# A change to a kernel

A Trainium2 kernel in Tile. Each change is traced through the code before it is run; then its result is given, and at the end why.

## The inputs

From the reference program:

~~~python
D_MODEL = 2048
BATCH = 1
SEQ = 512
DEPTH = 2
N_MIXERS = 2
N_NSA_LAYERS = (DEPTH + N_MIXERS - 1) // N_MIXERS
N_HGRN_LAYERS = DEPTH // N_MIXERS
RMS_EPS = 1e-6
NEG = -1e30
BIG = 1e30
NSA_HEADS = 16
NSA_KV_GROUPS = 4
NSA_HEAD_DIM = 128
NSA_REP = NSA_HEADS // NSA_KV_GROUPS
CMP_BLOCK = 32
CMP_STRIDE = 16
CMP_HIDDEN = NSA_HEAD_DIM
SEL_BLOCK = 64
SEL_TOPK = 16
WINDOW = 512
Q_BLOCK = 128
SEL_Q_CHUNK = 16
ROPE_THETA = 500000.0
ROPE_DIM = NSA_HEAD_DIM // 4
NSA_KVW = NSA_KV_GROUPS * NSA_HEAD_DIM
NSA_IN = NSA_HEADS * NSA_HEAD_DIM + 6 * NSA_KVW + 3 * NSA_HEADS + NSA_HEADS * NSA_HEAD_DIM
HGRN_HEADS = 16
HGRN_F_DIM = 128
HGRN_I_DIM = D_MODEL // HGRN_HEADS
HGRN_CHUNK = 32
HGRN_IN = 2 * HGRN_HEADS * HGRN_F_DIM + 2 * HGRN_HEADS * HGRN_I_DIM
kernel_name = "nsa_hgrn2_interleaved_hybrid"
_drawn_inputs = setup_inputs
def setup_inputs(seed: int = 0) -> dict:
    key = jax.random.key(seed)
    ks = jax.random.split(key, 20)
    f32 = jnp.float32
    D, d, l = D_MODEL, NSA_HEAD_DIM, CMP_BLOCK
    offset = jax.random.randint(ks[0], (BATCH,), 0, 4096, dtype=jnp.int32)
    positions = offset[:, None] + jnp.arange(SEQ, dtype=jnp.int32)[None, :]
    return {
        "x": jax.random.normal(ks[1], (BATCH, SEQ, D), f32),
        "positions": positions,
        "norm_w": 1.0 + 0.01 * jax.random.normal(ks[2], (DEPTH, D), f32),
        "final_norm_w": 1.0 + 0.01 * jax.random.normal(ks[3], (D,), f32),
        "nsa_w_in": jax.random.normal(ks[4], (N_NSA_LAYERS, D, NSA_IN), f32) * D ** -0.5,
        "nsa_ck_pos": 0.02 * jax.random.normal(ks[5], (N_NSA_LAYERS, l, d), f32),
        "nsa_ck_w1": jax.random.normal(ks[6], (N_NSA_LAYERS, l, d, CMP_HIDDEN), f32) * (l * d) ** -0.5,
        "nsa_ck_w2": jax.random.normal(ks[7], (N_NSA_LAYERS, CMP_HIDDEN, d), f32) * CMP_HIDDEN ** -0.5,
        "nsa_cv_pos": 0.02 * jax.random.normal(ks[8], (N_NSA_LAYERS, l, d), f32),
        "nsa_cv_w1": jax.random.normal(ks[9], (N_NSA_LAYERS, l, d, CMP_HIDDEN), f32) * (l * d) ** -0.5,
        "nsa_cv_w2": jax.random.normal(ks[10], (N_NSA_LAYERS, CMP_HIDDEN, d), f32) * CMP_HIDDEN ** -0.5,
        "nsa_w_out": jax.random.normal(ks[11], (N_NSA_LAYERS, NSA_HEADS * d, D), f32) * (NSA_HEADS * d) ** -0.5,
        "hgrn_w_in": jax.random.normal(ks[12], (N_HGRN_LAYERS, D, HGRN_IN), f32) * D ** -0.5,
        "hgrn_lb_logits": jax.random.normal(ks[13], (N_HGRN_LAYERS, HGRN_HEADS * HGRN_F_DIM), f32),
        "hgrn_gnorm_w": 1.0 + 0.01 * jax.random.normal(ks[14], (N_HGRN_LAYERS, HGRN_I_DIM), f32),
        "hgrn_w_out": jax.random.normal(ks[15], (N_HGRN_LAYERS, HGRN_HEADS * HGRN_I_DIM, D), f32) * (HGRN_HEADS * HGRN_I_DIM) ** -0.5,
    }
def setup_inputs(seed=0):
    import zlib
    import numpy as np
    out = dict(_drawn_inputs(seed))
    spreads = {}
    factors = {'norm_w': 7.409,
     'final_norm_w': 34.64,
     'nsa_ck_pos': 8.0,
     'nsa_cv_pos': 36.403,
     'hgrn_gnorm_w': 63.072}
    for name, (base, spread) in spreads.items():
        noise = np.random.default_rng([zlib.crc32(name.encode()), seed]).standard_normal(out[name].shape)
        drawn = base * np.exp(spread * noise) if base else spread * noise
        out[name] = __import__('jax').numpy.asarray(drawn.astype(out[name].dtype))
    for name, factor in factors.items():
        out[name] = (out[name] * factor).astype(out[name].dtype)
    return out
~~~

## The kernel

This version passes the check below. Parts that the changes do not touch are left out, as marked.

~~~python
import math
from contextlib import ExitStack
import numpy as np
import concourse.bass as bass
import concourse.tile as tile
from concourse import mybir
F32 = mybir.dt.float32
F32R = mybir.dt.float32r
U8 = mybir.dt.uint8
BF16 = mybir.dt.bfloat16
I32 = mybir.dt.int32
AF = mybir.ActivationFunctionType
ALU = mybir.AluOpType
PSUM = bass.MemoryType.PSUM
S = 512
D = 2048
NT = S // 128
KT = D // 128
EPS = 1e-6
NEG = -1e30
HD = 128
GROUPS = 4
REP = 4
N_HEADS = 16
NCMP = 31
CSTRIDE = 16
CBLOCK = 32
NSA_Q, NSA_KC, NSA_VC, NSA_KS, NSA_VS, NSA_KW, NSA_VW, NSA_GL, NSA_Z = (
    0, 2048, 2560, 3072, 3584, 4096, 4608, 5120, 5168)
HG_Q, HG_F, HG_I, HG_Z = 0, 2048, 4096, 6144
INV_FREQ = [1.0, 0.44036659598350525, 0.1939227432012558, 0.08539710193872452, 0.03760603070259094,
# ... lines 32 to 34 left out
def two_pi_parts(bits=12, n=3):
    out, rest = [], 2 * math.pi
    for _ in range(n):
        e = math.floor(math.log2(abs(rest))) + 1 - bits
        p = math.floor(rest / 2.0 ** e) * 2.0 ** e
        out.append(p)
        rest -= p
    return out
class Trunk:
    def __init__(self, ctx, tc, aps):
        self.tc, self.nc, self.ctx = tc, tc.nc, ctx
        self.__dict__.update(aps)
        pool = lambda name, bufs, **k: ctx.enter_context(tc.tile_pool(name=name, bufs=bufs, **k))
        self.consts = pool("consts", 1)
        self.wpool = pool("weights", 3)
        self.work = pool("work", 2)
        self.pproj = pool("pproj", 2, space=PSUM)
        self.ptr = pool("ptr", 2, space=PSUM)
        self.flip = 0
        self.ss = {}
        self.og = {}
    def copy(self, out, in_):
        self.flip ^= 1
        if self.flip:
            self.nc.scalar.copy(out, in_)
        else:
            self.nc.vector.tensor_copy(out, in_)
    def split(self, x, hi, lo, on_pool=False):
        self.nc.scalar.copy(hi, x)
        eng = self.nc.gpsimd if on_pool else self.nc.vector
        eng.tensor_tensor(out=lo, in0=x, in1=hi.bitcast(F32), op=ALU.subtract)
    def load_split(self, ap, shape, tags=("whi", "wlo"), share=False):
        raw = self.wpool.tile(shape, F32, name="raw", tag="raw")
        self.nc.sync.dma_start(raw, ap)
        parts, step = [], 512 // shape[2]
        for k0 in range(0, shape[1], step):
            n = min(step, shape[1] - k0)
            hi = self.wpool.tile([128, n, shape[2]], F32R, name=tags[0], tag=tags[0], bufs=4)
            lo = self.wpool.tile([128, n, shape[2]], F32R, name=tags[1], tag=tags[1], bufs=4)
            self.split(raw[:, k0:k0 + n, :], hi, lo, share and k0)
            parts += [(hi[:, k, :], lo[:, k, :]) for k in range(n)]
        return parts
    def proj(self, w, c0):
        acc = self.pproj.tile([128, S], F32, name="acc", tag="acc")
        for c in range(2):
            src = w[c * 1024:(c + 1) * 1024, c0:c0 + 128].rearrange("(k p) n -> p k n", p=128)
            for k, (hi, lo) in enumerate(self.load_split(src, [128, 8, 128])):
                kt = c * 8 + k
                first, last = kt == 0, kt == KT - 1
                self.nc.tensor.matmul(acc, hi, self.hhi[:, kt, :], start=first, stop=False)
                self.nc.tensor.matmul(acc, hi, self.hlo[:, kt, :], start=False, stop=False)
                self.nc.tensor.matmul(acc, lo, self.hhi[:, kt, :], start=False, stop=last)
        return acc
    def proj_pair(self, w, ca, cb):
        mm = self.nc.tensor.matmul
        units = []
        for c0, tags in ((ca, ("whi", "wlo")), (cb, ("ohi", "olo"))):
            parts = []
            for c in range(2):
                src = w[c * 1024:(c + 1) * 1024, c0:c0 + 128].rearrange("(k p) n -> p k n", p=128)
                parts += self.load_split(src, [128, 8, 128], tags)
            units.append((self.pproj.tile([128, S], F32, name="acc", tag="acc"), parts))
        for half in range(2):
            ts = slice(half * 256, (half + 1) * 256)
            for acc, parts in units:
                for kt, (hi, lo) in enumerate(parts):
                    mm(acc[:, ts], hi, self.hhi[:, kt, ts], start=kt == 0, stop=False)
                    mm(acc[:, ts], hi, self.hlo[:, kt, ts], start=False, stop=False)
                    mm(acc[:, ts], lo, self.hhi[:, kt, ts], start=False, stop=kt == KT - 1)
        return units[0][0], units[1][0]
    def out_proj(self, w, h0, og):
        nc = self.nc
        n = len(og)
        for e in range(4):
            es = slice(e * 512, (e + 1) * 512)
            src = w[h0 * 128:(h0 + n) * 128, es].rearrange("(k p) n -> p k n", p=128)
            parts = []
            for k0 in range(n - 2, -1, -2):
                parts = self.load_split(src[:, k0:k0 + 2], [128, 2, 512]) + parts
            for t in range(NT):
                ts = slice(t * 128, (t + 1) * 128)
                acc = self.pproj.tile([128, S], F32, name="acc", tag="acc")
                for k in range(n - 1, -1, -1):
                    (hi, lo), (ohi, olo) = parts[k], (o[:, ts] for o in og[k])
                    nc.tensor.matmul(acc, ohi, hi, start=k == n - 1, stop=False)
                    nc.tensor.matmul(acc, ohi, lo, start=False, stop=False)
                    nc.tensor.matmul(acc, olo, hi, start=False, stop=k == 0)
                xs = self.x_sb[t][:, es]
                nc.vector.tensor_tensor(out=xs, in0=acc, in1=xs, op=ALU.add)
    def out_proj_half(self, w, h0, og, tiles, then):
        nc = self.nc
        n = len(og)
        for e in range(8):
            es = slice(e * 256, (e + 1) * 256)
            src = w[h0 * 128:(h0 + n) * 128, es].rearrange("(k p) n -> p k n", p=128)
            parts = self.load_split(src, [128, n, 256], share=True)
            for t0 in tiles[::2]:
                acc = self.pproj.tile([128, S], F32, name="acc", tag="acc").rearrange("p (t n) -> p t n", t=2)
                for t in range(2):
                    ts = slice((t0 + t) * 128, (t0 + t + 1) * 128)
                    for k, (hi, lo) in enumerate(parts):
                        ohi, olo = (o[:, ts] for o in og[k])
                        nc.tensor.matmul(acc[:, t, :], ohi, hi, start=k == 0, stop=False)
                        nc.tensor.matmul(acc[:, t, :], ohi, lo, start=False, stop=False)
                        nc.tensor.matmul(acc[:, t, :], olo, hi, start=False, stop=k == n - 1)
                xs = self.x_all[:, t0:t0 + 2, es]
                nc.vector.tensor_tensor(out=xs, in0=acc, in1=xs, op=ALU.add)
                if e % 2:
                    then(t0, e // 2)
                    then(t0 + 1, e // 2)
    def transpose4(self, src, dst):
        p = self.ptr.tile([128, 4, 128], F32, name="pt", tag="pt")
        for j in range(4):
            self.nc.tensor.transpose(p[:, j, :], src[:, j * 128:(j + 1) * 128], self.ident)
        self.copy(dst, p)
    def rows_to_cols(self, pool, rows, n, dst):
        t = pool.tile([32, 128], F32, name="rows", tag="rows")
        self.nc.sync.dma_start(t[:n], rows)
        self.flip_rows(t[:n], n, dst)
    def flip_rows(self, t, n, dst):
        p = self.ptr.tile([128, 4, 128], F32, name="pt", tag="pt")
        self.nc.tensor.transpose(p[:, 0, :n], t, self.ident[:n, :n])
        self.nc.vector.tensor_copy(dst, p[:, 0, :n])
    def setup(self, ncon):
        self.ncon = ncon
        with self.tc.tile_pool(name="setuptmp", bufs=1) as tmp:
            self._setup(tmp)
            self.rope_tables()
    def _setup(self, tmp):
        nc, consts = self.nc, self.consts
        self.x_all = consts.tile([128, NT, D], F32, name="x_all")
        self.x_sb = [self.x_all[:, t, :] for t in range(NT)]
        rows = tmp.tile([2 * KT, 128], F32, name="nwrows")
        pos = self.positions
        self.pos_i = tmp.tile([32, S], I32, name="pos_i")
# ... lines 170 to 178 left out
        self.hhi = consts.tile([128, KT, S], F32R, name="hhi")
        self.hlo = consts.tile([128, KT, S], F32R, name="hlo")
        self.eps = consts.tile([128, 1], F32, name="eps")
        nc.vector.memset(self.eps, EPS)
        warm = tmp.tile([128, 1], F32, name="warm")
        nc.scalar.activation(warm, self.eps, AF.Sqrt)
        pj = self.pj = tmp.tile([128, 128], F32, name="pj")
        nc.gpsimd.iota(pj, pattern=[[-1, 128]], base=0, channel_multiplier=1,
                       allow_small_or_imprecise_dtypes=True)
        self.ident = consts.tile([128, 128], F32, name="ident")
        nc.vector.tensor_scalar(self.ident, pj, 0.0, None, op0=ALU.is_equal)
        self.causal = self.ncon.tile([128, S], F32, name="causal")
        nc.vector.memset(self.causal[:, :384], 0.0)
        nc.vector.tensor_scalar(self.causal[:, 384:], pj, 0.0, NEG, op0=ALU.is_lt, op1=ALU.mult)
        self.cmask = self.ncon.tile([128, NT, 32], F32, name="cmask")
        nc.gpsimd.iota(self.cmask, pattern=[[128, NT], [-CSTRIDE, 32]], base=-(CBLOCK - 1),
                       channel_multiplier=1, allow_small_or_imprecise_dtypes=True)
        nc.vector.tensor_scalar(self.cmask, self.cmask, 0.0, NEG, op0=ALU.is_lt, op1=ALU.mult)
        self.nw = consts.tile([128, 2 * KT], F32, name="nw")
        self.flip_rows(rows, 2 * KT, self.nw)
        for t in range(NT):
            for c in range(4):
                self.square_sum(t, c, tmp if t < 2 and c % 2 else None)
            self.norm(0, t, tmp)
    def rope_tables(self):
        with self.tc.tile_pool(name="ropetmp", bufs=2) as work:
            self._rope_tables(work)
    def _rope_tables(self, work):
        nc, consts = self.nc, self.consts
        R = 32
        rt = lambda name, tag="rope_b": work.tile([R, S], F32, name=name, tag=tag)
        row = work.tile([R, 16], F32, name="invrow", tag="small_a")
        for j, v in enumerate(INV_FREQ):
            nc.vector.memset(row[:, j:j + 1], v)
        pick = work.tile([R, 16], F32, name="pick", tag="small_b")
        pick2 = work.tile([R, 16], F32, name="pick2", tag="small_b")
        nc.vector.tensor_scalar(pick, self.pj[:R, :16], 0.0, None, op0=ALU.is_equal)
        nc.vector.tensor_scalar(pick2, self.pj[:R, :16], 16.0, None, op0=ALU.is_equal)
        nc.vector.tensor_tensor(out=pick, in0=pick, in1=pick2, op=ALU.add)
        nc.vector.tensor_tensor(out=pick, in0=pick, in1=row, op=ALU.mult)
        inv = work.tile([R, 1], F32, name="inv", tag="small_c")
        nc.vector.tensor_reduce(inv, pick, axis=mybir.AxisListType.X, op=ALU.add)
        sgn = work.tile([R, 1], F32, name="sgn", tag="small_d")
        nc.vector.tensor_scalar(sgn, self.pj[:R, 15:16], 0.0, None, op0=ALU.is_gt)
        nc.vector.tensor_scalar(sgn, sgn, 2.0, -1.0, op0=ALU.mult, op1=ALU.add)
        self.rt = self.ncon.tile([96, S], F32, name="rt")
        r = rt("r", "rope_d")
        nc.gpsimd.tensor_copy(r, self.pos_i)
        nc.gpsimd.tensor_scalar(r, r, inv, None, op0=ALU.mult)
        magic = 1.5 * 2.0 ** 23
        n = rt("n", "rope_e")
        nc.gpsimd.tensor_scalar(n, r, 1.0 / (2 * math.pi), magic, op0=ALU.mult, op1=ALU.add)
        nc.gpsimd.tensor_scalar(n, n, -magic, None, op0=ALU.add)
        nh = rt("nh", "rope_c")
        nc.gpsimd.tensor_scalar(nh, n, 1.0 / 2048, magic, op0=ALU.mult, op1=ALU.add)
        nc.gpsimd.tensor_scalar(nh, nh, -magic, 2048.0, op0=ALU.add, op1=ALU.mult)
        nc.gpsimd.tensor_tensor(out=n, in0=n, in1=nh, op=ALU.subtract)
        for c in two_pi_parts():
            for part in (nh, n):
                w = rt("w")
                nc.gpsimd.tensor_scalar(w, part, -c, None, op0=ALU.mult)
                nc.gpsimd.tensor_tensor(out=r, in0=r, in1=w, op=ALU.add)
        lim = 3.1415925
        nc.gpsimd.tensor_scalar(r, r, -lim, lim, op0=ALU.max, op1=ALU.min)
        ra = rt("ra")
        nc.vector.scalar_tensor_tensor(ra, r, -1.0, r, op0=ALU.mult, op1=ALU.max)
        half_pi = work.tile([R, 1], F32, name="half_pi", tag="small_e")
        nc.vector.memset(half_pi, math.pi / 2)
        nc.scalar.activation(self.rt[:32], ra, AF.Sin, scale=-1.0, bias=half_pi)
        nc.scalar.activation(self.rt[32:64], r, AF.Sin, scale=sgn)
    def square_sum(self, t, c, on_dve=None):
        if c == 0:
            self.ss[t] = self.work.tile([128, 4], F32, name="ss", tag="ss", bufs=4)
        xs, acc = self.x_sb[t][:, c * 512:(c + 1) * 512], self.ss[t][:, c:c + 1]
        junk = (on_dve or self.work).tile([128, S], BF16, name="junk", tag="junk", bufs=1)
        if on_dve:
            self.nc.vector.tensor_tensor_reduce(out=junk, in0=xs, in1=xs, scale=1.0, scalar=0.0,
                                                op0=ALU.mult, op1=ALU.add, accum_out=acc)
        else:
            self.nc.scalar.activation(junk, xs, AF.Square, accum_out=acc)
    def rstd_of(self, t):
        nc, work = self.nc, self.work
        rs = work.tile([128, 1], F32, name="rs", tag="rs")
        nc.vector.tensor_reduce(rs, self.ss[t], axis=mybir.AxisListType.X, op=ALU.add)
        nc.scalar.activation(rs, rs, AF.Sqrt, scale=1.0 / D, bias=self.eps)
        nc.vector.reciprocal(rs, rs)
        return rs
    def norm(self, layer, t, scale_on_pe=None, pool=None):
        nc, work = self.nc, self.work
        rs = self.rstd_of(t)
        ts = slice(t * 128, (t + 1) * 128)
        if scale_on_pe:
            diag = scale_on_pe.tile([128, 128], F32, name="diag", tag="diag", bufs=2)
            nc.vector.tensor_scalar(diag, self.ident, rs, None, op0=ALU.mult)
        for c in range(4):
            xs = self.x_sb[t][:, c * 512:(c + 1) * 512]
            p = self.ptr.tile([128, 4, 128], F32, name="pt", tag="pt")
            if scale_on_pe:
                for j in range(4):
                    nc.tensor.matmul(p[:, j, :], xs[:, j * 128:(j + 1) * 128], diag, start=True, stop=True)
            else:
                xn = pool.tile([128, S], F32, name="xn", tag="po"[c % 2])
                if c % 2:
                    nc.vector.tensor_scalar(xn, xs, rs, None, op0=ALU.mult)
                else:
                    nc.scalar.activation(xn, xs, AF.Copy, scale=rs)
                for j in range(4):
                    nc.tensor.transpose(p[:, j, :], xn[:, j * 128:(j + 1) * 128], self.ident)
            w = self.nw[:, layer * KT + c * 4:layer * KT + c * 4 + 4]
            y = work.tile([128, 4, 128], F32, name="y", tag="tmp", bufs=3)
            nc.vector.tensor_tensor(out=y, in0=p, in1=w[:, :, None].to_broadcast([128, 4, 128]), op=ALU.mult)
            self.split(y, self.hhi[:, c * 4:(c + 1) * 4, ts], self.hlo[:, c * 4:(c + 1) * 4, ts])
    def load_final_norm(self, pool, tags):
        fw = self.final_norm_w
        self.fw = []
        for c, tag in enumerate(tags):
            t = pool.tile([128, S], F32, name="fw", tag=tag)
            self.nc.sync.dma_start(t, bass.AP(tensor=fw.tensor, offset=fw.offset + c * S, ap=[[0, 128], [1, S]]))
            self.fw.append(t)
    def last_out_proj(self, w, h0, og, out):
        nc = self.nc
        n = len(og)
        src = w[h0 * 128:(h0 + n) * 128, :].rearrange("(k p) n -> p k n", p=128)
        for e in range(4):
            raw = self.wpool.tile([128, n, 512], F32, name="raw", tag="raw")
            nc.sync.dma_start(raw, src[:, :, e * 512:(e + 1) * 512])
            self.split(raw, self.hhi[:, e * n:(e + 1) * n, :], self.hlo[:, e * n:(e + 1) * n, :])
        for t in range(NT):
            ts = slice(t * 128, (t + 1) * 128)
            for e in range(4):
                acc = self.pproj.tile([128, S], F32, name="acc", tag="acc")
                for k in reversed(range(n)):
                    hi, lo = self.hhi[:, e * n + k, :], self.hlo[:, e * n + k, :]
                    ohi, olo = (o[:, ts] for o in og[k])
                    nc.tensor.matmul(acc, ohi, hi, start=k == n - 1, stop=False)
                    nc.tensor.matmul(acc, ohi, lo, start=False, stop=False)
                    nc.tensor.matmul(acc, olo, hi, start=False, stop=k == 0)
                xs = self.x_sb[t][:, e * 512:(e + 1) * 512]
                nc.vector.tensor_tensor(out=xs, in0=acc, in1=xs, op=ALU.add)
                self.square_sum(t, e)
                if e < 2:
                    nc.gpsimd.tensor_tensor(out=xs, in0=xs, in1=self.fw[e], op=ALU.mult)
                if e == 0 and t:
                    self.final_norm(t - 1, out)
        self.final_norm(NT - 1, out)
    def final_norm(self, t, out):
        nc = self.nc
        rs = self.rstd_of(t)
        for e in (2, 0, 3, 1):
            es = slice(e * 512, (e + 1) * 512)
            xs = self.x_sb[t][:, es]
            if e >= 2:
                nc.vector.scalar_tensor_tensor(xs, xs, rs, self.fw[e], op0=ALU.mult, op1=ALU.mult)
            else:
                nc.scalar.activation(xs, xs, AF.Copy, scale=rs)
            nc.sync.dma_start(out[0, t * 128:(t + 1) * 128, es], xs)
    def rope(self, acc, q):
        nc = self.nc
        nc.scalar.copy(q, acc)
        sw = self.work.tile([64, S], F32, name="sw", tag="sw", bufs=1)
        nc.vector.stream_shuffle(sw[32:], q[:32], [(i + 16) % 32 for i in range(32)])
        nc.vector.tensor_tensor(out=sw[:32], in0=sw[32:], in1=self.rt[32:64], op=ALU.mult)
        nc.vector.tensor_tensor(out=q[:32], in0=q[:32], in1=self.rt[:32], op=ALU.mult)
        nc.vector.tensor_tensor(out=q[:32], in0=q[:32], in1=sw[:32], op=ALU.add)
    def values(self, w, c0, tag):
        acc = self.proj(w, c0)
        vt = self.work.tile([128, S], F32, name="vt", tag="tmp", bufs=3)
        self.copy(vt, acc)
        p = self.ptr.tile([128, 4, 128], F32, name="pt", tag="pt")
        for j in range(NT):
            self.nc.tensor.transpose(p[:, j, :], vt[:, j * 128:(j + 1) * 128], self.ident)
        v = [self.att.tile([128, NT, 128], F32R, name=tag + n, tag=tag + n, bufs=1) for n in ("hi", "lo")]
        self.split(p, *v)
        return v
    def compress(self, cpool, w_in, c0, pos, w1, w2, rotate):
        nc, work = self.nc, self.work
        post = cpool.tile([128, CBLOCK], F32, name="post", tag="post")
        self.rows_to_cols(cpool, pos, CBLOCK, post)
        blk = [cpool.tile([128, 16, GROUPS, 32], F32, name=f"blk{i}", tag=f"blk{i}") for i in range(2)]
        accs = [lambda g=g: self.proj(w_in, c0 + g * 128) for g in range(GROUPS)]
        if rotate:
            pair = self.proj_pair(w_in, c0, c0 + 128)
            accs[:2] = [lambda: pair[0], lambda: pair[1]]
        for g in range(GROUPS):
            acc = accs[g]()
            kr = work.tile([128, S], F32, name="kr", tag="tmp", bufs=3)
            if rotate:
                self.rope(acc, kr)
            else:
                nc.scalar.copy(kr, acc)
            for i in range(2):
                nc.vector.tensor_tensor(
                    out=blk[i][:, :, g, :], in0=kr.rearrange("p (n l) -> p l n", l=16),
                    in1=post[:, i * 16:(i + 1) * 16, None].to_broadcast([128, 16, 32]), op=ALU.add)
        if rotate:
            self.gates(w_in)
        acc = self.pproj.tile([128, S], F32, name="acc", tag="acc")
        hid = acc[:, :GROUPS * NCMP].rearrange("p (g n) -> p g n", g=GROUPS)
        for c in range(4):
            raw = self.wpool.tile([128, 8, 128], F32, name="raw", tag="raw")
            nc.sync.dma_start(raw, w1[c * 8:(c + 1) * 8].rearrange("l d h -> d l h"))
            for k in range(8):
                l = c * 8 + k
                mv = blk[l // 16][:, l % 16, :, l // 16:l // 16 + NCMP]
                nc.tensor.matmul(hid, raw[:, k, :], mv, start=l == 0, stop=l == CBLOCK - 1)
        h = cpool.tile([128, GROUPS, 32], F32, name="hid", tag="hid")
        nc.vector.memset(h[:, :, NCMP:], 0.0)
        nc.scalar.activation(h[:, :, :NCMP], hid, AF.Silu)
        w2t = cpool.tile([128, 128], F32, name="w2t", tag="w2t")
        nc.sync.dma_start(w2t, w2)
        return h, w2t
    def gates(self, w_in):
        nc = self.nc
        acc = self.proj(w_in, NSA_GL)
        gs = self.work.tile([128, S], F32, name="gs", tag="tmp", bufs=3)
        nc.scalar.activation(gs[:48], acc[:48], AF.Sigmoid)
        p = self.ptr.tile([128, 4, 128], F32, name="pt", tag="pt")
        for j in range(NT):
            nc.tensor.transpose(p[:, j, :48], gs[:48, j * 128:(j + 1) * 128], self.ident[:48, :48])
        nc.vector.tensor_copy(self.gate, p[:, :, :48])
    def nsa(self):
        nc, work, consts, tc = self.nc, self.work, self.consts, self.tc
        w_in, w_out = self.nsa_w_in[0], self.nsa_w_out[0]
        self.kcmp = self.ncon.tile([128, GROUPS, 32], F32, name="kcmp")
        self.vcmp = self.rt[64:].rearrange("p (g e) -> p g e", g=GROUPS)
        self.gate = self.ncon.tile([128, NT, 48], F32, name="gate")
        with tc.tile_pool(name="cmp", bufs=1) as cpool:
            h, w2t = self.compress(cpool, w_in, NSA_KC, self.nsa_ck_pos[0], self.nsa_ck_w1[0],
                                   self.nsa_ck_w2[0], True)
            p = self.ptr.tile([128, 4, 128], F32, name="pt", tag="pt")
            nc.tensor.matmul(p[:, 0, :], w2t, h.rearrange("p g n -> p (g n)"), start=True, stop=True)
            nc.vector.tensor_copy(self.kcmp.rearrange("p g n -> p (g n)"), p[:, 0, :])
            h, w2t = self.compress(cpool, w_in, NSA_VC, self.nsa_cv_pos[0], self.nsa_cv_w1[0],
                                   self.nsa_cv_w2[0], False)
            p = self.ptr.tile([128, 4, 128], F32, name="pt", tag="pt")
            for g in range(GROUPS):
                nc.tensor.matmul(p[64:96, g, :], h[:, g, :], w2t, start=True, stop=True)
            nc.vector.tensor_copy(self.vcmp, p[64:96])
            self.lower_bounds(cpool)
        with ExitStack() as es:
            self.att = es.enter_context(tc.tile_pool(name="att", bufs=2))
            self.psc = es.enter_context(tc.tile_pool(name="psc", bufs=1, space=PSUM))
            self.pov = es.enter_context(tc.tile_pool(name="pov", bufs=1, space=PSUM))
            waiting = []
            for g in range(GROUPS):
                keys = [self.att.tile([128, 32 + 2 * S], F32R, name=n, tag=n, bufs=1) for n in ("khi", "klo")]
                self.split(self.kcmp[:, g, :], keys[0][:, :32], keys[1][:, :32])
                for b, c0 in enumerate((NSA_KS, NSA_KW)):
                    acc = self.proj(w_in, c0 + g * 128)
                    k = work.tile([128, S], F32, name="kr", tag="tmp", bufs=3)
                    self.rope(acc, k)
                    hi, lo = (x[:, 32:].rearrange("p (j b s) -> p b j s", b=2, s=128)[:, b] for x in keys)
                    self.split(k.rearrange("p (j s) -> p j s", s=128), hi, lo)
                vals = [self.values(w_in, NSA_VS + g * 128, "vs"), self.values(w_in, NSA_VW + g * 128, "vw")]
                for r in range(0, REP, 2):
                    h = g * REP + r
                    q = [self.query(w_in, h), self.query(w_in, h + 1)]
                    gates = lambda: [self.gate_z(w_in, *waiting.pop(0)) for _ in range(len(waiting))]
                    ov = self.attention(h, g, q, keys, vals, gates)
                    waiting = [(h, ov[0]), (h + 1, ov[1])]
                    if g < GROUPS - 1:
                        gates()
                    self.out_group(w_out, h)
            for h, ov in waiting:
                self.gate_z(w_in, h, ov)
            last = [self.og.pop(h) for h in range(12, 16)]
            for tiles in ((0, 1), (2, 3)):
                self.out_proj_half(w_out, 12, last, tiles, self.square_sum)
                for t in tiles:
                    self.norm(1, t, pool=self.att)
    def query(self, w_in, h):
        acc = self.proj(w_in, NSA_Q + h * 128)
        qr = self.work.tile([128, S], F32, name="qr", tag="tmp", bufs=3)
        self.rope(acc, qr)
        q = [self.att.tile([128, S], F32R, name=n, tag=n) for n in ("qhi", "qlo")]
        self.split(qr, *q)
        return q
    def gate_z(self, w_in, h, ov):
        nc, work = self.nc, self.work
        acc = self.proj(w_in, NSA_Z + h * 128)
        z = work.tile([128, S], F32, name="zs", tag="tmp", bufs=3)
        nc.scalar.activation(z, acc, AF.Silu)
        nc.vector.tensor_tensor(out=z, in0=ov, in1=z, op=ALU.mult)
        self.og[h] = self.split_o(z)
    def out_group(self, w_out, h):
        if h % 4 == 0 and h:
            self.out_proj(w_out, h - 4, [self.og.pop(i) for i in range(h - 4, h)])
    def attention(self, h, g, q, keys, vals, midway):
        nc, att = self.nc, self.att
        o = []
        order = (3, 1, 2, 0)
        ps = [self.weights(h + r, order[0], q[r], keys) for r in range(2)]
        for step, i in enumerate(order):
            n = (i + 1) * 128
            p2 = ps
            if step < NT - 1:
                ps = [self.weights(h + r, order[step + 1], q[r], keys) for r in range(2)]
            if step % 2 == 0:
                ov = self.pov.tile([128, 2, 2, 128], F32, name="ov", tag="ov")
            out = ov[:, :, i // 2, :]
            pc = self.ptr.tile([128, 4, 128], F32, name="pt", tag="pt")
            for r in range(2):
                nc.tensor.transpose(pc[:96, r, :], p2[r][:, 2 * n - 64:2 * n + 32], self.ident)
            pcs = att.tile([96, 2, 128], F32, name="pcs", tag="pcs", bufs=1)
            self.copy(pcs[64:], pc[64:96, :2, :])
            nc.tensor.matmul(out, self.vcmp[:, g, :], pcs[64:], start=True, stop=False)
            nb = 2 * (i + 1)
            for b0 in range(0, nb, 2):
                pt = self.ptr.tile([128, 2, 2, 128], F32, name="pt", tag="pt")
                for j in range(2):
                    c = (b0 + j) * 128
                    for r in range(2):
                        nc.tensor.transpose(pt[:, j, r, :], p2[r][:, c:c + 128], self.ident)
                phi, plo = (att.tile([128, 2, 2, 128], F32R, name=t, tag=t) for t in ("phi", "plo"))
                self.split(pt, phi, plo)
                for j in range(2):
                    b, s = divmod(b0 + j, i + 1)
                    vhi, vlo = (x[:, s, :] for x in vals[b])
                    nc.tensor.matmul(out, vhi, phi[:, j], start=False, stop=False)
                    nc.tensor.matmul(out, vlo, phi[:, j], start=False, stop=False)
                    nc.tensor.matmul(out, vhi, plo[:, j], start=False, stop=b0 + j == nb - 1)
            if step % 2:
                if step == 1:
                    midway()
                    o = [att.tile([128, S], F32, name="o", tag="o") for _ in range(2)]
                for r in range(2):
                    dst = o[r].rearrange("p (t two s) -> p t two s", two=2, s=128)[:, :, i % 2, :]
                    self.copy(dst, ov[:, r])
        return o
    def weights(self, h, i, q, keys):
        nc, att = self.nc, self.att
        scale = -(HD ** -0.5)
        n = (i + 1) * 128
        qhi, qlo = (x[:, i * 128:(i + 1) * 128] for x in q)
        sc = self.psc.tile([128, 3 * S], F32, name="sc", tag="sc")
        off = S - 288
        for k0 in (0, 288, 800):
            k1 = min(k0 + (288 if k0 == 0 else S), 32 + 2 * n)
            if k0 < k1:
                dst = sc[:, off + k0:off + k1]
                nc.tensor.matmul(dst, qhi, keys[0][:, k0:k1], start=True, stop=False)
                nc.tensor.matmul(dst, qhi, keys[1][:, k0:k1], start=False, stop=False)
                nc.tensor.matmul(dst, qlo, keys[0][:, k0:k1], start=False, stop=True)
        p = att.tile([128, 32 + (2 * S if i > 1 else S)], F32, name="p", tag="p" if i > 1 else "ps")
        nm = att.tile([128, 3], F32, name="nm", tag="nm", bufs=4)
        sm = att.tile([128, 3], F32, name="sm", tag="sm", bufs=4)
        wt = att.tile([128, 3], F32, name="wt", tag="wt", bufs=4)
        cols = [(2 * n, 2 * n + 32), (0, n), (n, 2 * n)]
        tiles = lambda x: x.rearrange("p (j s) -> p j s", s=128)
        pairs = sc[:, off + 32:].rearrange("p (j b s) -> p b j s", b=2, s=128)
        causal = tiles(self.causal[:, S - n:])
        for b in (1, 2, 0):
            a, e = cols[b]
            if b:
                out, src, mask = tiles(p[:, a:e]), pairs[:, b - 1, :i + 1], causal
            else:
                out, src, mask = p[:, a:e], sc[:, off:off + 32], self.cmask[:, i, :]
            nc.vector.tensor_tensor_reduce(out=out, in0=src, in1=mask, scale=scale,
                                           scalar=1e38 if b else 1e20, op0=ALU.add, op1=ALU.min,
                                           accum_out=nm[:, b:b + 1])
            nc.scalar.activation(p[:, a:e], p[:, a:e], AF.Exp, scale=-1.0, bias=nm[:, b:b + 1],
                                 accum_out=sm[:, b:b + 1])
        nc.vector.tensor_scalar(wt, sm, 1e-30, None, op0=ALU.max)
        nc.vector.reciprocal(wt, wt)
        nc.vector.tensor_tensor(out=wt, in0=wt, in1=self.gate[:, i, h::N_HEADS], op=ALU.mult)
        for b in range(3):
            a, e = cols[b]
            nc.vector.tensor_scalar(p[:, a:e], p[:, a:e], wt[:, b:b + 1], None, op0=ALU.mult)
        return p
    def split_o(self, o):
        hi = self.wpool.tile([128, S], F32R, name="ohi", tag="ohi", bufs=4)
        lo = self.wpool.tile([128, S], F32R, name="olo", tag="olo", bufs=4)
        self.split(o, hi, lo)
        return hi, lo
    def lower_bounds(self, tmp):
        nc, pool = self.nc, self.consts
        e, r, self.lb, self.oml = (pool.tile([128, N_HEADS], F32, name=n) for n in ("lbe", "lbr", "lb", "oml"))
        self.rows_to_cols(tmp, self.hgrn_lb_logits.rearrange("l (h p) -> (l h) p", p=128), N_HEADS, r)
        nc.vector.tensor_tensor(out=e, in0=r, in1=r, op=ALU.subtract)
        nc.scalar.activation(e, e, AF.Exp)
        nc.vector.reciprocal(r, e)
        nc.vector.tensor_tensor(out=e, in0=e, in1=r, op=ALU.mult)
        nc.vector.tensor_tensor(out=self.lb, in0=e, in1=e, op=ALU.subtract)
        nc.vector.tensor_scalar(self.oml, self.lb, -1.0, 1.0, op0=ALU.mult, op1=ALU.add)
        self.gw = pool.tile([128, 1], F32, name="gw")
        nc.sync.dma_start(self.gw, self.hgrn_gnorm_w.rearrange("l p -> p l"))
    def level_tiles(self, pool):
        self.attT = []
        for i in range(2):
            t = pool.tile([128, NT, 128], F32, name=f"attT{i}")
            self.nc.gpsimd.memset(t, 0.0)
            self.attT.append(t)
        self.pick = [pool.tile([128, 128], F32R, name=f"pick{i}") for i in range(3)]
        self.lmask = {}
        for i in range(5):
            mask = pool.tile([128, 64], U8, name=f"lm{i}")
            self.lmask[1 << i] = mask.rearrange("p (m h) -> p m h", h=1 << i)
    def level_masks(self):
        nc, hp = self.nc, self.hp
        ints = hp.tile([128, 4, 128], I32, name="ints", tag="zz")
        flags = hp.tile([128, 4, 128], I32, name="flags", tag="zz")
        ones = hp.tile([128, 4, 128], F32, name="ones", tag="o")
        si, ti, xr, lo = (ints[:, i, :] for i in range(4))
# ... lines 582 to 584 left out
        nc.vector.tensor_scalar(lo, ti, 3, None, op0=ALU.bitwise_and)
# ... lines 586 to 590 left out
        for i, (hx, mask) in enumerate(self.lmask.items()):
# ... lines 592 to 596 left out
    def hgrn(self, out):
        nc, work, tc = self.nc, self.work, self.tc
        w_in, w_out = self.hgrn_w_in[0], self.hgrn_w_out[0]
        with ExitStack() as es:
            hc = es.enter_context(tc.tile_pool(name="hgc", bufs=1))
            self.level_tiles(hc)
            self.hp = hp = es.enter_context(tc.tile_pool(name="hg", bufs=2))
            self.plv = es.enter_context(tc.tile_pool(name="plv", bufs=2, space=PSUM))
            self.pst = es.enter_context(tc.tile_pool(name="pst", bufs=1, space=PSUM))
            self.pho = es.enter_context(tc.tile_pool(name="pho", bufs=1, space=PSUM))
            late = None
            for h in range(N_HEADS):
                o = self.hgrn_head(w_in, h)
                if h == N_HEADS - 2:
                    late = o
                    continue
                if late:
                    self.hgrn_gate(w_in, w_out, h - 1, late)
                self.hgrn_gate(w_in, w_out, h, o)
            self.load_final_norm(hp, ("f", "K", "Q", "I"))
            self.out_proj(w_out, 12, [self.og.pop(12), self.og.pop(13)])
            self.last_out_proj(w_out, 14, [self.og.pop(14), self.og.pop(15)], out)
    def hgrn_head(self, w_in, h):
        nc, work, hp = self.nc, self.work, self.hp
        lb, oml = self.lb[:, h:h + 1], self.oml[:, h:h + 1]
        Q = hp.tile([128, S], F32, name="Q", tag="Q")
        K = hp.tile([128, S], F32, name="K", tag="K")
        f = hp.tile([128, S], F32, name="f", tag="f")
        cf, cq = HG_F + h * 128, HG_Q + h * 128
        acc, accq = self.proj_pair(w_in, cf, cq) if h == 0 else (self.proj(w_in, cf), None)
        nc.scalar.activation(f, acc, AF.Sigmoid)
        nc.scalar.activation(K, acc, AF.Sigmoid, scale=-1.0)
        nc.vector.tensor_scalar(f, f, oml, lb, op0=ALU.mult, op1=ALU.add)
        nc.vector.tensor_scalar(K, K, oml, None, op0=ALU.mult)
        acc = accq if h == 0 else self.proj(w_in, cq)
        nc.scalar.activation(Q, acc, AF.Sigmoid)
        nc.vector.tensor_tensor(out=Q, in0=acc, in1=Q, op=ALU.mult)
        acc = self.proj(w_in, HG_I + h * 128)
        it = work.tile([128, S], F32, name="it", tag="sw", bufs=1)
        self.copy(it, acc)
        I = hp.tile([128, S], F32, name="I", tag="I").rearrange("p (c i) -> p c i", c=NT)
# ... lines 638 to 641 left out
        def summed(w, parts):
            n = w.shape[1]
            whi = hp.tile([128, S], F32R, name="Whi", tag="Whi", bufs=1)[:, :n]
            wlo = hp.tile([128, S], F32R, name="Wlo", tag="Wlo", bufs=1)[:, :n]
            self.split(w, whi, wlo)
            width = n // len(parts)
            p = self.plv.tile([128, S], F32, name="lv", tag="lv")[:, :width]
            for i, e in enumerate(parts):
                cs = slice(i * width, (i + 1) * width)
                nc.tensor.matmul(p, e, whi[:, cs], start=i == 0, stop=False)
                nc.tensor.matmul(p, e, wlo[:, cs], start=False, stop=i == len(parts) - 1)
            return p
        def near(hx):
            w = hp.tile([128, S], F32, name="w", tag="w", bufs=1)
# ... lines 656 to 674 left out
        while hx < 128:
# ... lines 676 to 681 left out
            else:
                p = self.plv.tile([128, S], F32, name="lv", tag="lv")
# ... lines 684 to 707 left out
            nt = hp.tile([128, nb], F32, name=f"tot{hx}", tag=f"tot{hx}", bufs=1)
# ... lines 709 to 711 left out
        KT_ = hp.tile([128, 3, 128], F32, name="KT", tag="KT", bufs=1)
        p = self.ptr.tile([128, 4, 128], F32, name="pt", tag="pt")
# ... lines 714 to 716 left out
        sp = self.pst.tile([128, 4, 128], F32, name="sp", tag="sp")
        for c in range(3):
            nc.tensor.matmul(sp[:, c, :], KT_[:, c, :], I[:, c, :], start=True, stop=True)
        st = hp.tile([128, 3, 128], F32, name="st", tag="st", bufs=1)
# ... lines 721 to 724 left out
        po = self.pho.tile([128, 4, 128], F32, name="po", tag="po")
# ... lines 726 to 729 left out
        o = hp.tile([128, NT, 128], F32, name="o", tag="o")
        ss = hp.tile([128, NT], F32, name="hss", tag="hss")
        for c in range(NT):
            nc.scalar.activation(o[:, c, :], po[:, c, :], AF.Square, accum_out=ss[:, c:c + 1])
        nc.scalar.activation(ss, ss, AF.Sqrt, scale=1.0 / 128, bias=self.eps)
# ... lines 735 to 738 left out
    def hgrn_gate(self, w_in, w_out, h, o):
        nc, work, hp = self.nc, self.work, self.hp
        acc = self.proj(w_in, HG_Z + h * 128)
        z = hp.tile([128, S], F32, name="zz", tag="zz")
        nc.scalar.activation(z, acc, AF.Sigmoid)
        nc.vector.tensor_tensor(out=z, in0=acc, in1=z, op=ALU.mult)
        self.out_group(w_out, h)
        p = self.ptr.tile([128, 4, 128], F32, name="pt", tag="pt")
        for c in range(NT):
            nc.tensor.transpose(p[:, c, :], o[:, c, :], self.ident)
        oz = work.tile([128, S], F32, name="oz", tag="tmp", bufs=3)
        nc.vector.scalar_tensor_tensor(oz, p.rearrange("p a b -> p (a b)"), self.gw, z, op0=ALU.mult, op1=ALU.mult)
        self.og[h] = self.split_o(oz)
def body(tc, out, **aps):
    with ExitStack() as ctx:
        t = Trunk(ctx, tc, aps)
        with tc.tile_pool(name="ncon", bufs=1) as ncon:
            t.setup(ncon)
            t.nsa()
        t.hgrn(out)
_INS = ["x", "positions", "norm_w", "final_norm_w", "nsa_w_in", "nsa_ck_pos", "nsa_ck_w1", "nsa_ck_w2",
        "nsa_cv_pos", "nsa_cv_w1", "nsa_cv_w2", "nsa_w_out", "hgrn_w_in", "hgrn_lb_logits",
        "hgrn_gnorm_w", "hgrn_w_out"]
def kernel(**inputs):
# ... lines 763 to 766 left out
    for name in _INS:
        a = np.ascontiguousarray(inputs[name])
        arrays[f"in_{name}_dram"] = a
        aps[name] = nc.dram_tensor(f"in_{name}_dram", a.shape, mybir.dt.from_np(a.dtype),
                                   kind="ExternalInput").ap()
    out = nc.dram_tensor("out_0_dram", (1, S, D), F32, kind="ExternalOutput").ap()
# ... lines 773 to 777 left out
~~~

## The check

Each version is built for the chip and then run in the instruction-level simulator with its race detector on. The run must end, and the outputs must be finite and agree with the reference within bounds. A version can fail by a data race, a semaphore race, a deadlock, NaN or inf, wrong values, a read of memory that it has not written, or a refusal by the build. The simulator fills memory that was never written with NaN and refuses most reads of bytes that still belong to an earlier tile. Tile gives a tile its slot at its first write; tiles of one tag take their slots in the order in which the code first writes them, while other ready work may be reordered; a deadlock over slots is found when the kernel is built. The race detector takes semaphore waits and drains, with what follows from them, as order. Queue order serves between TensorE's matmuls and transposes, except in the row-tile case below; on another engine it does not order a compute instruction's write after an earlier compute instruction's read, whatever the distance. It also counts as data races, when nothing orders them, two engines on one PSUM bank and 32-partition quadrant, reads included; two matmuls from different row tiles of one tiling mode into one bank and quadrant; and two Pool instructions in which different Q7 cores both read or both write the same 16 partitions, the cores being counted from each operand's start partition. A wait on an engine's compute instruction covers its earlier compute instructions. Most reads of SBUF or PSUM bytes last written under another tensor's name are refused, padding included.

## Change 1, to the kernel above

~~~diff
--- before.py
+++ after.py
@@ -70,7 +70,7 @@
         for k0 in range(0, shape[1], step):
             n = min(step, shape[1] - k0)
             hi = self.wpool.tile([128, n, shape[2]], F32R, name=tags[0], tag=tags[0], bufs=4)
-            lo = self.wpool.tile([128, n, shape[2]], F32R, name=tags[1], tag=tags[1], bufs=4)
+            lo = self.wpool.tile([128, n, shape[2]], F32R, name=tags[1], tag=tags[1], bufs=4 if tags[1] == "olo" else 3)
             self.split(raw[:, k0:k0 + n, :], hi, lo, share and k0)
             parts += [(hi[:, k, :], lo[:, k, :]) for k in range(n)]
         return parts
@@ -221,7 +221,7 @@
         sgn = work.tile([R, 1], F32, name="sgn", tag="small_d")
         nc.vector.tensor_scalar(sgn, self.pj[:R, 15:16], 0.0, None, op0=ALU.is_gt)
         nc.vector.tensor_scalar(sgn, sgn, 2.0, -1.0, op0=ALU.mult, op1=ALU.add)
-        self.rt = self.ncon.tile([96, S], F32, name="rt")
+        self.rt = self.ncon.tile([64, S], F32, name="rt")
         r = rt("r", "rope_d")
         nc.gpsimd.tensor_copy(r, self.pos_i)
         nc.gpsimd.tensor_scalar(r, r, inv, None, op0=ALU.mult)
@@ -350,7 +350,7 @@
         v = [self.att.tile([128, NT, 128], F32R, name=tag + n, tag=tag + n, bufs=1) for n in ("hi", "lo")]
         self.split(p, *v)
         return v
-    def compress(self, cpool, w_in, c0, pos, w1, w2, rotate):
+    def compress(self, cpool, w_in, c0, pos, w1, w2, rotate, copies):
         nc, work = self.nc, self.work
         post = cpool.tile([128, CBLOCK], F32, name="post", tag="post")
         self.rows_to_cols(cpool, pos, CBLOCK, post)
@@ -381,9 +381,10 @@
                 l = c * 8 + k
                 mv = blk[l // 16][:, l % 16, :, l // 16:l // 16 + NCMP]
                 nc.tensor.matmul(hid, raw[:, k, :], mv, start=l == 0, stop=l == CBLOCK - 1)
-        h = cpool.tile([128, GROUPS, 32], F32, name="hid", tag="hid")
-        nc.vector.memset(h[:, :, NCMP:], 0.0)
-        nc.scalar.activation(h[:, :, :NCMP], hid, AF.Silu)
+        h = cpool.tile([128, GROUPS, copies, 32], F32, name="hid", tag=f"hid{copies}")
+        nc.vector.memset(h[:, :, :, NCMP:], 0.0)
+        for i in range(copies):
+            nc.scalar.activation(h[:, :, i, :NCMP], hid, AF.Silu)
         w2t = cpool.tile([128, 128], F32, name="w2t", tag="w2t")
         nc.sync.dma_start(w2t, w2)
         return h, w2t
@@ -400,20 +401,22 @@
         nc, work, consts, tc = self.nc, self.work, self.consts, self.tc
         w_in, w_out = self.nsa_w_in[0], self.nsa_w_out[0]
         self.kcmp = self.ncon.tile([128, GROUPS, 32], F32, name="kcmp")
-        self.vcmp = self.rt[64:].rearrange("p (g e) -> p g e", g=GROUPS)
+        self.vcmp = self.ncon.tile([96, GROUPS, 128], F32R, name="vcmp")
         self.gate = self.ncon.tile([128, NT, 48], F32, name="gate")
         with tc.tile_pool(name="cmp", bufs=1) as cpool:
             h, w2t = self.compress(cpool, w_in, NSA_KC, self.nsa_ck_pos[0], self.nsa_ck_w1[0],
-                                   self.nsa_ck_w2[0], True)
+                                   self.nsa_ck_w2[0], True, 1)
             p = self.ptr.tile([128, 4, 128], F32, name="pt", tag="pt")
-            nc.tensor.matmul(p[:, 0, :], w2t, h.rearrange("p g n -> p (g n)"), start=True, stop=True)
+            nc.tensor.matmul(p[:, 0, :], w2t, h.rearrange("p g c n -> p (g c n)"), start=True, stop=True)
             nc.vector.tensor_copy(self.kcmp.rearrange("p g n -> p (g n)"), p[:, 0, :])
             h, w2t = self.compress(cpool, w_in, NSA_VC, self.nsa_cv_pos[0], self.nsa_cv_w1[0],
-                                   self.nsa_cv_w2[0], False)
+                                   self.nsa_cv_w2[0], False, 3)
             p = self.ptr.tile([128, 4, 128], F32, name="pt", tag="pt")
             for g in range(GROUPS):
-                nc.tensor.matmul(p[64:96, g, :], h[:, g, :], w2t, start=True, stop=True)
-            nc.vector.tensor_copy(self.vcmp, p[64:96])
+                nc.tensor.matmul(p[:96, g, :], h[:, g].rearrange("p c n -> p (c n)"), w2t, start=True, stop=True)
+            nc.scalar.copy(self.vcmp, p[:96])
+            nc.vector.tensor_tensor(out=self.vcmp[32:64], in0=p[32:64], in1=self.vcmp[32:64].bitcast(F32),
+                                    op=ALU.subtract)
             self.lower_bounds(cpool)
         with ExitStack() as es:
             self.att = es.enter_context(tc.tile_pool(name="att", bufs=2))
@@ -478,10 +481,11 @@
             out = ov[:, :, i // 2, :]
             pc = self.ptr.tile([128, 4, 128], F32, name="pt", tag="pt")
             for r in range(2):
-                nc.tensor.transpose(pc[:96, r, :], p2[r][:, 2 * n - 64:2 * n + 32], self.ident)
-            pcs = att.tile([96, 2, 128], F32, name="pcs", tag="pcs", bufs=1)
-            self.copy(pcs[64:], pc[64:96, :2, :])
-            nc.tensor.matmul(out, self.vcmp[:, g, :], pcs[64:], start=True, stop=False)
+                nc.tensor.transpose(pc[:96, r, :], p2[r][:, 2 * n:2 * n + 96], self.ident)
+            pcs = att.tile([96, 2, 128], F32R, name="pcs", tag="pcs", bufs=1)
+            nc.scalar.copy(pcs, pc[:96, :2, :])
+            nc.vector.tensor_tensor(out=pcs[64:], in0=pc[64:96, :2, :], in1=pcs[64:].bitcast(F32), op=ALU.subtract)
+            nc.tensor.matmul(out, self.vcmp[:, g, :], pcs, start=True, stop=False)
             nb = 2 * (i + 1)
             for b0 in range(0, nb, 2):
                 pt = self.ptr.tile([128, 2, 2, 128], F32, name="pt", tag="pt")
@@ -519,31 +523,33 @@
                 nc.tensor.matmul(dst, qhi, keys[0][:, k0:k1], start=True, stop=False)
                 nc.tensor.matmul(dst, qhi, keys[1][:, k0:k1], start=False, stop=False)
                 nc.tensor.matmul(dst, qlo, keys[0][:, k0:k1], start=False, stop=True)
-        p = att.tile([128, 32 + (2 * S if i > 1 else S)], F32, name="p", tag="p" if i > 1 else "ps")
+        p = att.tile([128, 96 + (2 * S if i > 1 else S)], F32, name="p", tag="p" if i > 1 else "ps")
         nm = att.tile([128, 3], F32, name="nm", tag="nm", bufs=4)
         sm = att.tile([128, 3], F32, name="sm", tag="sm", bufs=4)
         wt = att.tile([128, 3], F32, name="wt", tag="wt", bufs=4)
-        cols = [(2 * n, 2 * n + 32), (0, n), (n, 2 * n)]
+        pc = att.tile([128, 32], F32, name="pc", tag="pc", bufs=4)
+        parts = [pc, p[:, :n], p[:, n:2 * n]]
         tiles = lambda x: x.rearrange("p (j s) -> p j s", s=128)
         pairs = sc[:, off + 32:].rearrange("p (j b s) -> p b j s", b=2, s=128)
         causal = tiles(self.causal[:, S - n:])
         for b in (1, 2, 0):
-            a, e = cols[b]
+            e = parts[b]
             if b:
-                out, src, mask = tiles(p[:, a:e]), pairs[:, b - 1, :i + 1], causal
+                out, src, mask = tiles(e), pairs[:, b - 1, :i + 1], causal
             else:
-                out, src, mask = p[:, a:e], sc[:, off:off + 32], self.cmask[:, i, :]
+                out, src, mask = e, sc[:, off:off + 32], self.cmask[:, i, :]
             nc.vector.tensor_tensor_reduce(out=out, in0=src, in1=mask, scale=scale,
                                            scalar=1e38 if b else 1e20, op0=ALU.add, op1=ALU.min,
                                            accum_out=nm[:, b:b + 1])
-            nc.scalar.activation(p[:, a:e], p[:, a:e], AF.Exp, scale=-1.0, bias=nm[:, b:b + 1],
+            nc.scalar.activation(e, e, AF.Exp, scale=-1.0, bias=nm[:, b:b + 1],
                                  accum_out=sm[:, b:b + 1])
         nc.vector.tensor_scalar(wt, sm, 1e-30, None, op0=ALU.max)
         nc.vector.reciprocal(wt, wt)
         nc.vector.tensor_tensor(out=wt, in0=wt, in1=self.gate[:, i, h::N_HEADS], op=ALU.mult)
-        for b in range(3):
-            a, e = cols[b]
-            nc.vector.tensor_scalar(p[:, a:e], p[:, a:e], wt[:, b:b + 1], None, op0=ALU.mult)
+        for b in (1, 2):
+            nc.vector.tensor_scalar(parts[b], parts[b], wt[:, b:b + 1], None, op0=ALU.mult)
+        nc.vector.tensor_scalar(p[:, 2 * n:2 * n + 96].rearrange("p (c n) -> p c n", c=3),
+                                pc[:, None, :].to_broadcast([128, 3, 32]), wt[:, 0:1], None, op0=ALU.mult)
         return p
     def split_o(self, o):
         hi = self.wpool.tile([128, S], F32R, name="ohi", tag="ohi", bufs=4)
~~~

### Trace

**Step 1. Inventory, in diff order.**
- `load_split`: the `lo` tile's `bufs` becomes 3 for tag `wlo` and stays 4 for `olo`. The `whi` and `ohi` tags keep 4.
- `rt` shrinks from 96 to 64 partitions, still 2048 B per partition.
- `compress` gains `copies`. `h` becomes `[128, GROUPS, copies, 32]` under tags `hid1` and `hid3`, with one Silu per copy.
- `vcmp` becomes its own `[96, GROUPS, 128]` F32R tile in `ncon`. The value matmul writes `p[:96, g, :]`, followed by a scalar copy and a vector subtract on partitions 32 to 63.
- `attention`: transposes read `p2[r][:, 2n:2n+96]`. `pcs` is F32R over 96 partitions, and the matmul has K = 96.
- `weights`: `p` grows by 64 columns. A new `pc` tile `[128, 32]` with 4 buffers holds the compressed part, which is written three times into `p`.

**Step 2. Stacked arithmetic.** `vcmp` holds hi in rows 0 to 31, `p - hi` in 32 to 63 and hi in 64 to 95. `pcs` holds hi, hi, and lo in 64 to 95. The K = 96 product is vhi·phi + vlo·phi + vhi·plo, the same three terms as the other splits. Values close.

**Step 3. `h` and its views.** For copies = 3, `h[:, :, :, NCMP:]` zeroes column 31 of each copy, and the activations write `[128, 4, 31]` from `hid` of that shape. `h[:, g]` flattens to 96 contiguous columns, so the output covers partitions 0 to 95 of one bank. For copies = 1 the flattening gives 128 columns, as `p[:, 0, :]` expects. All columns are written before reading.

**Step 4. Operands on the engines.** The `vcmp` subtract has `p[32:64]` in PSUM and one SBUF input starting at 32, with output at 32. The `pcs` subtract uses 64 throughout. Each has only one PSUM tensor input, within the limit in the Trainium skill's page "PSUM — Partial Sum Buffer". Output and in1 are identical addresses, element for element. The writes are 4-byte into SBUF. Scalar and vector accesses to the same `p` or `pc` bank belong to one tile, so they are serialised. Legal.

**Step 5. Columns of `p`.** For i = 3, n = 512, the last column is 1024 + 96 = 1120, equal to the width. For i = 2 it is 864 of 1120. For i = 1 it is 512 + 96 = 608, equal to the `ps` width. For i = 0 it is 352. The final `tensor_scalar` writes all 96 columns from `pc`, which the reduce and Exp filled. `pc[:, None, :].to_broadcast([128, 3, 32])` matches the output `[128, 3, 32]`. No unwritten read.

**Step 6. Space in the attention phase, in bytes per partition.** Printed `consts`: 32768·3 + eps 32 + ident 512 + nw 128 + four bounds 256 + gw 32 = 98304 + 960 = 99264. `ncon`: causal 2048, cmask 512, rt 2048, kcmp 512, gate 768, vcmp 2048 = 7936. Weights: raw 3·4096 = 12288, whi 8192, wlo 6144, ohi 8192, olo 8192 = 43008. Work: ss 128, junk 1024, rs 64, tmp 6144, sw 2048 = 9408. If `junk` keeps its stated `bufs=1`, only 512 belongs there, making 8896.
`att`: keys 8448, values 8192, q 8192, p 2·4480 = 8960, ps 2·2432 = 4864, nm/sm/wt 384, pc 512, pcs 1024, phi/plo 8192, o 4096 = 52864.

**Step 7. Correction and total.** `junk` is BF16 512 wide with `bufs=1`: 1024 B, one slot, so 9408 is right and the remark about 512 was wrong. The sum is 99264 + 7936 + 43008 + 9408 + 52864 = 212480, against about 208 KiB = 212992 usable. It fits by a few hundred bytes on the printed tiles (`_setup` is partly left out). With `wlo` at 4 it would be 214528 and would not fit, which accounts for the cut in the first hunk.

**Step 8. Does a plain `proj` survive three `wlo` slots?** Each `load_split` of `[128, 8, 128]` has step 4 and makes two tiles. Tiles 0 and 1 serve c = 0, and 2 and 3 serve c = 1. Tile 3 takes slot 0, freed after the matmuls for kt 0 to 3, which need nothing later. This works. `out_proj_half` uses `[128, 4, 256]`, step 2, so two tiles per e; it works too.

**Step 9. `proj_pair`.** For the first unit, tags are `("whi", "wlo")` and four `wlo` tiles are collected in `parts` before any matmul. Half 0 reads tiles 0 to 3, then half 1 reads tiles 0 to 3 again. Tile 3's first write needs tile 0 released, whose last reader is half 1 at kt 3. That matmul stands after half 0 at kt 12 to 15, which read tile 3. Could half 1 move ahead? The two halves share one `acc` bank, and TensorE pairs there keep queue order, so no. The cycle closes. The second unit uses `olo`, which keeps 4.

**Step 10. `out_proj` with four heads, independent of that ordering.** `out_group` at h = 4 passes four entries. `load_split(src[:, k0:k0+2], [128, 2, 512])` has step 1, so each call makes two tiles. The `wlo` write order is k = 2, 3, 0, 1.
- The fourth, k = 1, needs one of the slots of k = 2, 3 and 0.
- Each of these slots is freed only after `nc.tensor.matmul(acc, ohi, lo, ...)` with its k at t = 3.
- `acc` at t = 3 is the fourth tile of a two-slot tag. It needs the accumulator of t = 1 drained by the vector add.
- That add needs the t = 1 group finished, including its matmul on `lo` of k = 1, which is not yet written.

No reordering of ready work breaks this: the t = 0 and t = 1 groups both need the fourth tile. With 4 slots, all four tiles were resident and the loop ran.

**Step 11. Remaining places.** The final `out_proj` in `hgrn` has n = 2, two tiles, and is unaffected. `last_out_proj` writes into `hhi`/`hlo`, not `wlo`. `rt` is read only at rows 0 to 63 by `rope`, so the smaller tile holds. The `hid1`/`hid3` tags add 1536 B while `att` is not open.

**Step 12. Weighing.** The numerical restructuring looks sound and the space closes narrowly; omitted lines could hold small tiles, a minor risk of refusal for space. The slot cycle on `wlo` is certain: it is met first in `proj_pair` for the compressed keys and again in the four-head `out_proj`, the latter on any schedule. The forecast is a slot deadlock found when the kernel is built.

Verdict before the run: it deadlocks (chance of passing: 2 in 100).

### Result

The version deadlocked.

~~~text
DeadlockException: Deadlock detected!
Tile wlo_415 (needed by I-417, InstTensorTensor from kernel.py::65) is waiting for a slot of tag 'wlo' (without tag= or offset=, a tile's tag is its name) of pool 'weights' (bufs=3); all of that tag's slots are held by wlo_401, wlo_405, wlo_411.
Tile whi_653 (needed by I-655, InstTensorCopy from kernel.py::63) is waiting for a slot of tag 'whi' (without tag= or offset=, a tile's tag is its name) of pool 'weights' (bufs=4); all of that tag's slots are held by whi_400, whi_404, whi_410, whi_414.
Tile w2t_1278 (needed by I-1279, InstDMACopy from kernel.py::389) is waiting for a slot of tag 'w2t' (without tag= or offset=, a tile's tag is its name) of pool 'cmp' (bufs=1); all of that tag's slots are held by w2t_927.
Tile raw_729 (needed by I-730, InstDMACopy from kernel.py::68) is waiting for a slot of tag 'raw' (without tag= or offset=, a tile's tag is its name) of pool 'weights' (bufs=3); all of that tag's slots are held by raw_408, raw_651, raw_685.
Tile rows_1291 (needed by I-1292, InstDMACopy from kernel.py::152) is waiting for a slot of tag 'rows' (without tag= or offset=, a tile's tag is its name) of pool 'cmp' (bufs=1); all of that tag's slots are held by rows_933.
If the tiles on a line above must be live at the same time, raise bufs= for their tag or give some of them another tag.
  line 779, in kernel: with tile.TileContext(nc, schedule_with_timeline_sim=True) as tc:
~~~

## Trying a fix

Steps 9 and 10 found this: `wlo_415` is the fourth `wlo` tile, its three slots held by `wlo_401`, `wlo_405`, `wlo_411`; the other lines queue behind it. Step 7 prices the needed fourth slot, so `junk` and `pcs` share tag `sw`, and `pc` keeps one buffer.

~~~diff
--- before.py
+++ after.py
@@ -71,5 +71,5 @@
             n = min(step, shape[1] - k0)
             hi = self.wpool.tile([128, n, shape[2]], F32R, name=tags[0], tag=tags[0], bufs=4)
-            lo = self.wpool.tile([128, n, shape[2]], F32R, name=tags[1], tag=tags[1], bufs=4 if tags[1] == "olo" else 3)
+            lo = self.wpool.tile([128, n, shape[2]], F32R, name=tags[1], tag=tags[1], bufs=4)
             self.split(raw[:, k0:k0 + n, :], hi, lo, share and k0)
             parts += [(hi[:, k, :], lo[:, k, :]) for k in range(n)]
@@ -251,5 +251,5 @@
             self.ss[t] = self.work.tile([128, 4], F32, name="ss", tag="ss", bufs=4)
         xs, acc = self.x_sb[t][:, c * 512:(c + 1) * 512], self.ss[t][:, c:c + 1]
-        junk = (on_dve or self.work).tile([128, S], BF16, name="junk", tag="junk", bufs=1)
+        junk = (on_dve or self.work).tile([128, S], BF16, name="junk", tag="sw", bufs=1)
         if on_dve:
             self.nc.vector.tensor_tensor_reduce(out=junk, in0=xs, in1=xs, scale=1.0, scalar=0.0,
@@ -483,5 +483,5 @@
             for r in range(2):
                 nc.tensor.transpose(pc[:96, r, :], p2[r][:, 2 * n:2 * n + 96], self.ident)
-            pcs = att.tile([96, 2, 128], F32R, name="pcs", tag="pcs", bufs=1)
+            pcs = self.work.tile([96, 2, 128], F32R, name="pcs", tag="sw", bufs=1)
             nc.scalar.copy(pcs, pc[:96, :2, :])
             nc.vector.tensor_tensor(out=pcs[64:], in0=pc[64:96, :2, :], in1=pcs[64:].bitcast(F32), op=ALU.subtract)
@@ -528,5 +528,5 @@
         sm = att.tile([128, 3], F32, name="sm", tag="sm", bufs=4)
         wt = att.tile([128, 3], F32, name="wt", tag="wt", bufs=4)
-        pc = att.tile([128, 32], F32, name="pc", tag="pc", bufs=4)
+        pc = att.tile([128, 32], F32, name="pc", tag="pc", bufs=1)
         parts = [pc, p[:, :n], p[:, n:2 * n]]
         tiles = lambda x: x.rearrange("p (j s) -> p j s", s=128)
~~~

Four `wlo` slots again hold every tile that `proj_pair` and the four-head `out_proj` keep live. The attention total becomes 212480 + 2048 - 1024 - 1024 - 384 = 212096 bytes against about 208 KiB. Users of `sw` and `pc` finish without needing a later tile of the same tag, so no new cycle is expected. The remaining risks are tiles in the left-out lines and a fault in the stacked K = 96 product that the deadlock hid; a pass is likely. Chance of passing: 82 in 100.

The patched version passed the check.

The run confirms that the patched version builds without the slot deadlock and agrees with the reference; it was not run on a chip. The patch cures the fault and keeps the stacked K = 96 product. It gives up the change's cut of `wlo`, the own slots of `junk` and `pcs`, and three of the four `pc` buffers. No run tested those three reductions singly, or shows that each was needed. The 212096 B total counts only tiles on printed lines.

## Why change 1 failed

A slot returns only after its tile's last accessor, so a tag needs as many slots as tiles that must be live together. In `proj_pair`, `for half in range(2)` outside the loop over `parts` makes that four for `wlo`; in the four-head `out_proj` the loop over `t` outside the loop over `k` does the same. Before the change, `bufs=4` on the `lo` line held exactly these four.

On a chip. The build stops while the instructions are being ordered, so no program exists and nothing reaches a chip.

The trace in hindsight. The forecast was right, and step 9 decided it. One step is false: step 6 says "only 512 belongs there, making 8896". `junk` is 512 BF16 elements, 1024 B, so `work` takes 9408 B, as step 7 corrects. Step 10's four-head `out_proj` cycle was not reached by a run of its own; the patched version removes it as well, with four slots. The result does not show the size of the margin, which step 7 counts on the printed tiles. The pass of the patched version bears out that the restructured product agrees with the reference.

To carry over. When a change lowers `bufs` of a tag, count for every caller how many tiles are collected before the first one's last reader. A loop that passes over the whole list twice needs a slot for each tile where, as in `proj_pair`, the second pass cannot move ahead of the first.
